# A change to a kernel

A Trainium2 kernel in raw Bass. Each change is traced through the code before it is run; then its result is given, and at the end why.

## The inputs

From the reference program:

~~~python
D_MODEL = 1024
BATCH = 1
SEQ = 2048
DEPTH = 1
DEC_BATCH = 8
DEC_SEQ = 8
PAST_LEN = 4096
PAGE_SIZE = 128
N_MIXERS = 4
W_GRP = D_MODEL // N_MIXERS
D_IN = 9 * W_GRP
LRU_HEADS = 4
LRU_HD = W_GRP // LRU_HEADS
LRU_CONV = 4
LRU_C = 8.0
SCONV_W = 3
S5_CH = 16
S5_GROUPS = W_GRP // S5_CH
S5_STATE = 64
ATT_HEADS = 4
HEAD_DIM = W_GRP // ATT_HEADS
PATTERNS = ((128, 1), (512, 4), (2048, 16))
MAX_WINDOW = 2048
Q_BLK = 128
REL_BUCKETS = 32
REL_MAX_DIST = 2048
N_GROUPS = 4
EXP_PER_GROUP = 8
N_EXPERTS = N_GROUPS * EXP_PER_GROUP
TOP_K = 2
D_EXPERT = 512
MOE_BLK = 128
EPS = 1e-6
NEG = -1e30
kernel_name = 'hybrid_parallel_groups_decode_step'
~~~

The reference program's inputs, by name, type and shape:

~~~text
x_prompt: float32 [1, 2048, 1024]
x_sample: float32 [8, 8, 1024]
c_prompt: float32 [1, 1024]
c_sample: float32 [8, 1024]
state_lru_h: float32 [1, 8, 256]
state_lru_conv: float32 [1, 8, 3, 256]
state_sconv: float32 [1, 8, 2, 256]
state_s5_re: float32 [1, 8, 16, 64]
state_s5_im: float32 [1, 8, 16, 64]
cache_win_k: float32 [1, 8, 2048, 4, 64]
cache_win_v: float32 [1, 8, 2048, 4, 64]
rel_bias: float32 [32, 4]
mod_w: float32 [1, 1024, 6144]
mod_b: float32 [1, 6144]
norm_mix: float32 [1, 1024]
norm_ffn: float32 [1, 1024]
w_in: float32 [1, 1024, 2304]
lru_conv_w: float32 [1, 4, 256]
lru_conv_b: float32 [1, 256]
lru_wa: float32 [1, 4, 64, 64]
lru_ba: float32 [1, 256]
lru_wx: float32 [1, 4, 64, 64]
lru_bx: float32 [1, 256]
lru_lambda: float32 [1, 256]
sconv_w: float32 [1, 3, 256]
s5_log_dt: float32 [1, 16]
s5_a_re: float32 [1, 16, 64]
s5_a_im: float32 [1, 16, 64]
s5_b_re: float32 [1, 16, 64, 16]
s5_b_im: float32 [1, 16, 64, 16]
s5_c_re: float32 [1, 16, 16, 64]
s5_c_im: float32 [1, 16, 16, 64]
s5_d: float32 [1, 256]
s5_glu_w: float32 [1, 256, 512]
s5_glu_b: float32 [1, 512]
q_norm: float32 [1, 64]
k_norm: float32 [1, 64]
out_norm: float32 [1, 1024]
w_out: float32 [1, 1024, 1024]
router_g_w: float32 [1, 1024, 4]
router_g_b: float32 [1, 4]
router_e_w: float32 [1, 1024, 32]
router_e_b: float32 [1, 32]
moe_w_gate: float32 [1, 32, 1024, 512]
moe_w_up: float32 [1, 32, 1024, 512]
moe_w_down: float32 [1, 32, 512, 1024]
~~~

## The kernel

This version passes the check below. Parts that the changes do not touch are left out, as marked.

~~~python
from contextlib import ExitStack
import numpy as np
import concourse.bass as bass
from concourse import mybir
F32 = mybir.dt.float32
I32 = mybir.dt.int32
ALU = mybir.AluOpType
ACT = mybir.ActivationFunctionType
AX = mybir.AxisListType
P = 128
D = 1024
KT = D // P
TP = 2048
NB, NS = 8, 8
T = TP + NB * NS
W = 256
NT = -(-T // P)
# ... lines 18 to 44 left out
HB = 64
RUNB = T // 128 + 1
NBLK = 32 * RUNB + 1
LOW, HIGH = slice(0, HB), slice(HB, P)
# ... lines 49 to 58 left out
SECOND = ["att_exp", "att_max", "att_o", "att_pT", "att_ptA", "att_ptV", "att_pv", "att_s", "dest_ready", "g_mm",
          "b7_full", "b7_free", "h2T_ready", "h2_ready", "h2_stored", "hT_mm", "hT_ready", "h_ready2", "mrg_d",
          "mrg_e", "mrg_o", "mrg_rstd", "odT_ready", "prj_free", "prj_mm", "qb_ready",
          "route_const", "route_done", "rt_e", "rt_mm", "rt_oh", "silu", "smp_exp", "smp_max", "smp_o", "smp_pT",
# ... lines 63 to 70 stand in the diff
    for step in schedule:
        base[step] = n
        n += tiles.get(step[0], 0)
    return base
def build(nc, A, O):
    with ExitStack() as ctx:
        sems = {}
        def S(name):
            name = AGAIN.get(name, name)
            if name not in sems:
                sems[name] = ctx.enter_context(nc.semaphore(name))
            return sems[name]
        def linker(eng, name):
            count = [0]
            def link(ins):
                count[0] += 1
                ins.then_inc(S(name), 1)
                eng.wait_ge(S(name), count[0])
            return link
        arena = ctx.enter_context(nc.sbuf_tensor("arena", [P, 53200], F32))
        top = [0]
        def take(n, at=None):
            if at is None:
                at = top[0]
                top[0] += n
            assert at + n <= 53200, (at, n)
            return arena[:, at:at + n]
        bank = [ctx.enter_context(nc.psum_tensor(f"bank{i}", [P, 512], F32)) for i in range(8)]
        ident = take(P)
# ... lines 100 to 111 stand in the diff
        s5_at = top[0]
        s5p = take(16 * 16).rearrange("p (n g) -> p n g", n=16)
        s5b = take(4 * 256).rearrange("p (n g c) -> p n g c", n=4, g=16)
# ... lines 115 to 117 left out
        ff_at = top[0]
        ff = take(GH * 9 * 16).rearrange("p (g d c) -> p g d c", g=GH, d=9)
        toep = take(GH * P).rearrange("p (g m) -> p g m", g=GH)
        emat_at = top[0]
        emat = take(GH * P).rearrange("p (g m) -> p g m", g=GH)
        emat2 = take(GH * P).rearrange("p (g m) -> p g m", g=GH)
        hfin_at = top[0]
# ... lines 125 to 127 left out
        h_at = top[0]
        hT = take(KT * T).rearrange("p (k t) -> p k t", k=KT)
        w_at = top[0]
        wz = take(3 * 1024).rearrange("p (n k m) -> p n k m", n=3, k=KT)
        zst = take(2 * T).rearrange("p (n t) -> p n t", n=2)
        m_at = top[0]
        BW = 2144
        buf = [take(BW) for _ in range(9)]
        m_end = top[0]
        wqkv = take(6144, w_at).rearrange("p (k n) -> p k n", k=KT)
# ... lines 138 to 149 left out
        top[0] = s5_at + 3072
        grow = take(3072).rearrange("p (n d) -> p n d", n=3)
        ts = take(2056, s5_at + 3072)
# ... lines 153 to 156 left out
        assert top[0] <= h_at
        top[0] = h_at
# ... lines 159 to 161 left out
        kc_at = top[0]
        top[0] += 8192
        w2 = take(2048, kc_at).rearrange("p (k n) -> p k n", k=2)
        w2g = take(2048, kc_at + 2048).rearrange("p (k n) -> p k n", k=2)
        kc = take(2 * 2560, kc_at).rearrange("p (n h k) -> p n h k", n=2, h=2)
        sss = take(1288, kc_at + 5120)
        qb = take(512, kc_at + 6408).rearrange("p (b n m) -> p b n m", b=NB, n=2)
        vc_at = top[0]
# ... lines 170 to 173 left out
        vc = take(2 * 2560, vc_at).rearrange("p (n k c) -> p n k c", n=2, k=10)
        vn = take(512, vc_at + 5120).rearrange("p (b c) -> p b c", b=2)
        spp = take(1288, vc_at + 5632)
        sov = take(256, vc_at + 6920)
        spt = take(11 * P).rearrange("p (n m) -> p n m", n=11)
        shift_s = take(1024, top[0] - 11 * P)
        rw = take(288).rearrange("p (k n) -> p k n", k=KT)
        rb = take(36)
# ... lines 182 to 188 stand in the diff
        v1 = take(4096).rearrange("p (b c) -> p b c", b=16)
# ... lines 190 to 204 stand in the diff
        rk = take(2 * P).rearrange("p (n i e) -> p n i e", n=2, i=4)
        gx, one4, pen = (take(16).rearrange("p (i e) -> p i e", i=4) for _ in range(3))
        m1, mn, dif, gp, p1 = (take(4) for _ in range(5))
        m2 = take(4)
        cnt, cbase, nblk, ends, starts, ones32, le, ohu, tu = (take(32) for _ in range(9))
        pay = take(NT * 8).bitcast(I32).rearrange("p (i k w) -> p i k w", i=NT, k=2)
        payf = take(NT * 8, top[0] - NT * 8).rearrange("p (i k w) -> p i k w", i=NT, k=2)
        slot = take(24).rearrange("p (n i k) -> p n i k", n=3, k=2)
        rowi = take(NT * 2).bitcast(I32).rearrange("p (i k) -> p i k", k=2)
# ... lines 214 to 216 left out
        io_i = take(33).bitcast(I32)
        assert top[0] <= vc_at
        w0 = [take(4096, m_at + 3072 + 4096 * n) for n in range(3)]
        w1 = [take(4096, kc_at + 4096 * n) for n in range(3)]
        wg, wu, wd = ([w[n].rearrange("p (k n) -> p k n", k=k) for w in (w0, w1)] for n, k in ((0, KT), (1, KT), (2, 4)))
        assert kc_at + 3 * 4096 <= vc_at + 4096
        yb = take(2 * 1024, vc_at + 6144).rearrange("p (s d) -> p s d", s=2)
        g2p = take(1024, vc_at + 8192)
        fac = take(1024, vc_at + 9216)
        assert vc_at + 8192 + 2048 <= m_at
        top[0] = s5_at
# ... lines 228 to 257 left out
        mod_d = dram("mod_d", (9, 6144))
# ... lines 259 to 265 left out
        sk3_d = dram("sk3_d", (4, NS, L3))
        att_d = dram("att_d", (2, TP, 264))
        smp_d = dram("smp_d", (NB, 4, NS, 64))
        xp_d = dram("xp_d", (T, D))
        h2_d = dram("h2_d", (T, D))
        tok_d = dram("tok_d", (P * NBLK, 4), I32)
        tok_v = tok_d.rearrange("(p b) w -> p b w", p=P)
        def zc(i, *cs):
            return [("z", i, c) for c in (cs or range(5))]
        def tile(i):
            return ([("qkv", i)] if i < NT else []) + ([("qkn", i - 1)] if 1 <= i <= NT else []) + ([("qkt", i - 2)] if i >= 2 else [])
        SCHEDULE = [("mod",), ("norm1",), *(("z", i, c) for c in range(3) for i in range(2)), ("modp", 0),
# ... lines 278 to 281 left out
                    *zc(8, 1), ("s5a", 1, 2), *zc(8, 2), ("s5a", 1, 3), *zc(8, 3, 4), ("s5b", 1), *zc(9, 0, 1, 2), ("s5c", 1),
                    *zc(9, 3, 4), *zc(10, 0, 1, 2), ("gluy",), *zc(10, 3, 4), ("tabl",), ("glu", 0), *zc(11, 0, 1), ("wq",), *zc(11, 2, 3, 4), ("glu", 1),
                    ("gluo",), ("sqC",), *tile(0), *tile(1), ("tab",), ("outC",), ("Ac", 0), *tile(2), ("outCn",), ("A", 0), ("Aw", 0), ("Ac", 1),
# ... lines 285 to 293 stand in the diff
                k0 = max(n - 1, 0)
                BLOCKS.append((0, c, slice(n * QB, (n + 1) * QB), slice(k0 * QB, (n + 1) * QB), range(k0, n + 1)))
            for r in range(4):
                BLOCKS.append((1, c, slice(r + 4 * QB * c, r + 4 * (QB * (c + 1) - 1) + 1, 4),
# ... lines 298 to 304 stand in the diff
        XI = {n: m for m, (f, n) in enumerate(WITEMS) if f == "x"}
        def w_at(n):
            return TP if n % NT == 0 else P * (n % NT - 1)
        def w_rows(n):
            return T - TP if n % NT == 0 else P
# ... lines 310 to 327 stand in the diff
            return [(f, n) for f, n in [("ao", u - 3), *pair, ("at", u - 1), ("ap", u - 2)] if f in ("we", "wsc") or 0 <= n < NU]
        VPART = ((0, 4), (4, 8), (8, 11))
        def sample(u):
            out = []
            if u in (28, 56):
                out.append(("so", u // 28 - 1))
            hf, n = divmod(u, 28)
            if hf < 2:
                for f, first in (("sS", 3), ("sV", 18)):
                    for p in range(2):
                        if 0 <= n - first - 6 * p < 3:
                            out.append((f, 2 * hf + p, n - first - 6 * p))
                if n == 13:
                    out += [("sB", hf), ("sE", hf)]
                if 15 <= n < 18:
                    out.append(("sT", hf, n - 15))
            return out
        def tiles(i, j):
            out = [[("pe", i - 1, 1), ("x", i - 1), ("m1", i + 1)],
                   [("m2", i + 1), ("l", i - 2), ("xt", i)],
                   [],
                   [("n3", i - 1)],
                   [("pe", i, 0), ("ma", i + 2), ("st", i - 1)],
                   [("mo", i + 1)],
                   [("t", i - 1, 0)],
                   [("t", i - 1, 1)]][j]
            out = ([("p", i, j // 4)] if j % 4 == 3 else []) + out
            out = [s for s in out if 0 <= s[1] < NT]
            if (i, j) == (-1, 4):
                out.append(("growv", 0))
            if (i, j) == (-1, 5):
                out.append(("grow", 1))
            if (i, j) == (0, 0):
                out.append(("growv", 1))
            if (i, j) == (7, 0):
                out.append(("rinit",))
            if (i, j) == (12, 1):
                out.append(("pre",))
            return out + ROUTE.get((i, j), [])
        RSTEPS = ["r0", "r1", "r2", "re", "rk", "r3", "r4", "sc"]
        ROUTE = {}
        for b, i in ((0, 8), (1, 10), (2, 13), (3, 17)):
            for j, names in ((2, RSTEPS[:1]), (4, RSTEPS[1:2]), (6, RSTEPS[2:4])):
                ROUTE.setdefault((i, j), []).extend((f, b) for f in names)
# ... lines 372 to 385 stand in the diff
            return range(4 * b, min(4 * b + 4, NT))
        ZN = {s[1:]: n for n, s in enumerate(s for s in SCHEDULE if s[0] == "z")}
        TILES = {"A": 10, "s5prep": 4, "s5a": 4, "s5b": 5, "s5c": 8, "outA": 5, "outB": 5, "outC": 5, "glu": 10, "qkt": 1, "tab": 7}
        base = ring_plan(SCHEDULE, TILES)
# ... lines 390 to 396 left out
        MIX = [s for s in SCHEDULE if s[0] in DONE]
        def done_before(*step):
            return sum(1 for s in MIX if SCHEDULE.index(s) < SCHEDULE.index(step))
# ... lines 400 to 404 left out
        def run(steps):
            for step in SCHEDULE:
                f = steps.get(step[0])
# ... lines 408 to 420 left out
            return f
        def rows(i):
# ... lines 423 to 429 stand in the diff
        def merged(i):
            return i + 1 - (i > OWN)
        def row_count(i):
            return T - TP if i == OWN else P
# ... lines 434 to 454 left out
        def _(sp):
            def mod(step):
# ... lines 457 to 460 left out
                def part(c):
# ... lines 462 to 486 left out
            def mod_half(p, hs):
                for h in hs:
                    n = 4 + 4 * p + h
                    sp.dma_start(modrow[32 * h:32 * h + 9, p], A["mod_b"][0:1, 512 * n:512 * n + 512].broadcast_to([9, 512])).then_inc(S(f"ld_modb{p}"), 16)
# ... lines 491 to 493 left out
            def modp(step, p):
# ... lines 495 to 498 left out
                for h in range(4):
                    n = 4 + 4 * p + h
                    sp.dma_start(mod_d[:, 512 * n:512 * n + 512], modrow[32 * h:32 * h + 9, p]).then_inc(S(f"st_mod{p}"), 16)
# ... lines 502 to 510 left out
            def qkv(step, i):
# ... lines 512 to 518 left out
                if i == 1:
                    sp.dma_start(O["y"][T:T + P].rearrange("p (h d) -> p h d", h=2), zero.unsqueeze(1).broadcast_to([P, 2, 512])).then_inc(S("st_zero"), 16)
                    sp.dma_start(O["y"][T + P:T + P + 64].rearrange("p (h d) -> p h d", h=2), zero[0:64].unsqueeze(1).broadcast_to([64, 2, 512])).then_inc(S("st_zero"), 16)
# ... lines 522 to 527 left out
            def bar(step, n):
                if n == 1:
                    for q in range(3):
                        sp.wait_ge(S(f"st_k{q}"), 16 * len(range(q, NT, 3)))
                    sp.wait_ge(S("st_qkT"), 16 * NT)
# ... lines 533 to 541 left out
            def tab(step, n):
# ... lines 543 to 545 left out
                if n == 1:
                    sp.wait_ge(S("st_tab"), 16)
                    for h in range(4):
                        row = tab_d[h:h + 1]
                        sp.dma_start(sk1_d[h], row[:, 0:L1].broadcast_to([P, L1])).then_inc(S("st_skew"), 16)
                        sp.dma_start(sk2_d[h], row[:, L1:L1 + L2].broadcast_to([P, L2])).then_inc(S("st_skew"), 16)
                        sp.dma_start(sk3_d[h], row[:, L1 + L2:].broadcast_to([8, L3])).then_inc(S("st_skew"), 16)
# ... lines 553 to 557 left out
            def ldq(step, c):
# ... lines 559 to 561 left out
                sp.wait_ge(S("st_qkT"), 16 * min(4 * c + 4, NT))
# ... lines 563 to 576 left out
            def smp_out(step, hf):
                sp.wait_ge(S("smp_o"), hf + 1)
                sp.dma_start(smp_d[4 * hf:4 * hf + 4].rearrange("b h s c -> (b h s) c"), so).then_inc(S("st_smp"), 16)
# ... lines 580 to 586 stand in the diff
                    for q in range(2):
                        sp.wait_ge(S(f"st_att{q}"), 64 * (t0 // 512 + 1))
                    sp.dma_start(ma[:, i % 2].rearrange("p q h c -> p q (h c)"),
                                 att_d[:, t0:t0 + P].rearrange("q t c -> t q c")).then_inc(S(f"ld_ma{i % 2}"), 16)
                else:
                    sp.wait_ge(S("st_smp"), 32)
                    for b in range(NB):
                        sp.dma_start(od[8 * b:8 * b + 8, i % 2].rearrange("p (h c) -> p h c", h=4),
                                     smp_d[b].rearrange("h s c -> s h c")).then_inc(S("ld_od"), 16)
            def part_mix(step, n):
                r, t0 = w_rows(n), w_at(n)
                if n >= 2:
                    sp.wait_ge(S("w_mm"), n - 1)
# ... lines 600 to 639 stand in the diff
                sp.dma_start(out, rows_of.unsqueeze(1).broadcast_to([NB, NS, D])).then_inc(S(done), 16)
            def grows(step, own):
                if own:
                    sp.wait_ge(S("smp_o"), 2)
                    for rows_to, c in ((x1[0:64, OWN], 2), (h2[0:64, OWN], 4), (shift_s[0:64], 3)):
# ... lines 645 to 659 left out
            def pre(step):
                sp.wait_ge(S("att_s"), NU)
                sp.wait_ge(S("att_pv"), NU)
                weights_of(0, None)
            def stored(step):
# ... lines 665 to 668 left out
                sp.dma_start(g2p, mod_d[0:1, 5 * D:6 * D].broadcast_to([P, D])).then_inc(S("ld_g2"), 16)
                sp.wait_ge(S("b7_free"), B7["l", NT - 1] + 1)
# ... lines 671 to 673 left out
            def moe(step):
                sp.wait_ge(S("route_done"), 1)
                sp.wait_ge(S("st_tok"), 16 * 2 * NT)
# ... lines 677 to 686 left out
        def _(pool):
# ... lines 688 to 699 left out
            def load_xa(j):
                xa = ztile(XA, j)
                pool.dma_start(buf[5][:, 3:3 + TP], xa[:, 0:TP]).then_inc(S("ld_lru"), 16)
                pool.dma_start(buf[5][:, 3 + TP:3 + TP + 88].rearrange("p (b s) -> p b s", b=NB)[:, :, 3:11],
                               xa[:, TP:T].rearrange("p (b s) -> p b s", b=NB)).then_inc(S("ld_lru"), 16)
            def load_ga(j):
                pool.dma_start(buf[6][:, 0:T], ztile(GA, j)).then_inc(S("ld_ga"), 16)
            def gluo(step):
                pool.wait_ge(S("mx_full"), base["glu", 1] + 10)
                load_xa(0)
                load_ga(0)
            def conv(step, j):
# ... lines 712 to 718 left out
                pool.dma_start(O["s_lru_conv"][rows], st[:, 12:36].rearrange("p (b s) -> p b s", b=NB)).then_inc(S("st_mix"), 16)
# ... lines 720 to 732 left out
            def sconv(step, j):
# ... lines 734 to 738 left out
                pool.dma_start(O["s_sconv"][rows], st[:, 2:18].rearrange("p (b s) -> p b s", b=NB)).then_inc(S("st_mix"), 16)
# ... lines 740 to 742 left out
            def outA(step):
                pool.wait_ge(S("mx_full"), base["outA",] + 5)
# ... lines 745 to 783 left out
            def bar(step, n):
# ... lines 785 to 788 left out
            def smp(step):
# ... lines 790 to 799 left out
                def values(b):
                    if b >= 2:
                        pool.wait_ge(S("smp_pv"), b - 1)
                    pool.dma_start(vc[:, b % 2], A["vc"][b]).then_inc(S(f"ld_vc{b % 2}"), 16)
                    pool.dma_start(vn[0:8, b % 2], O["v"][TP + 8 * b:TP + 8 * b + 8]).then_inc(S(f"ld_vc{b % 2}"), 16)
                for f, b in ((keys, 0), (keys, 1), (values, 0), (values, 1), (keys, 2), (keys, 3), (keys, 4), (keys, 5), (values, 2), (values, 3),
                             (values, 4), (values, 5), (keys, 6), (keys, 7)):
                    f(b)
                pool.dma_start(rw, A["rw"]).then_inc(S("ld_wo"), 16)
                pool.dma_start(rb[0:1], A["rb"]).then_inc(S("ld_wo"), 16)
                values(6)
# ... lines 811 to 824 stand in the diff
                    for w in range(2):
                        link(pool.iota(pay[:, 0:1, k, w], pattern=[[0, 1]], base=0, channel_multiplier=1))
                        link(pool.iota(pay[:, 2:NT, k, w], pattern=[[P, NT - 2]], base=P, channel_multiplier=1))
                    link(pool.iota(pay[:, OWN:OWN + 1, k, 0], pattern=[[0, 1]], base=TP, channel_multiplier=1))
                    link(pool.iota(pay[:, OWN:OWN + 1, k, 1], pattern=[[0, 1]], base=T + P, channel_multiplier=1))
                link(pool.iota(io_i[:, 0:32], pattern=[[1, 32]], base=-64, channel_multiplier=0))
                link(pool.iota(io_i[:, 32:33], pattern=[[0, 1]], base=0, channel_multiplier=1))
                link(pool.memset(tri, 1.0))
                link(pool.affine_select(out=tri, in_=tri, compare_op=ALU.is_gt, fill=0.0, base=0, pattern=[[1, P]], channel_multiplier=-1))
# ... lines 834 to 840 stand in the diff
                    r = row_count(i)
                    for k in range(2):
                        pool.indirect_dma_start(out=tok_d, out_offset=bass.IndirectOffsetOnAxis(ap=rowi[0:r, i, k:k + 1], axis=0),
                                                in_=pay[0:r, i, k], in_offset=None).then_inc(S("st_tok"), 16)
            def moe(step):
                def gather(n, s):
                    b = entry(pool, blk, n, 0, NBLK - 1)
# ... lines 848 to 850 left out
                    pool.tensor_copy(tokc[:, s:s + 1].unsqueeze(1), toks[:, bass.ds(b, 1), 0:1]).then_inc(S("tok_copied"), 1)
# ... lines 852 to 855 left out
                def factors(n, s):
                    b = entry(pool, blk, n, 0, NBLK - 1)
                    pool.tensor_copy(cur[:, s:s + 1], toks[:, bass.ds(b, 1), 2:4]).then_inc(S("cur_copied"), 1)
                def add(n, s):
                    b = entry(pool, blk, n, 0, NBLK - 1)
# ... lines 861 to 863 left out
                    pool.tensor_copy(sidx[:, s:s + 1].unsqueeze(1), toks[:, bass.ds(b, 1), 1:2]).then_inc(S("sid_copied"), 1)
# ... lines 865 to 881 left out
                pool.wait_ge(S("att_pT"), NU)
                pool.wait_ge(S("att_pv"), NU)
                pool.wait_ge(S("st_tok"), 16 * 2 * NT)
                pool.dma_start(toks, tok_v).then_inc(S("ld_toks"), 16)
# ... lines 886 to 908 left out
        def _(act):
# ... lines 910 to 1073 left out
            def bar(step, n):
# ... lines 1075 to 1093 left out
            def att_turned(step, u):
                if u % 2:
                    w = 128 * len(BLOCKS[u // 4][4])
                    act.wait_ge(S("att_pT"), u + 1)
                    if u >= 4:
                        act.wait_ge(S("att_pv"), u - 3)
                    link(act.copy(pt[:, u % 4, 0:w], turned(u)))
                    act.sem_inc(S("att_ptA"), 1)
# ... lines 1102 to 1225 left out
        def _(dve):
# ... lines 1227 to 1479 left out
                dve.sem_inc(S("s5_et"), 1)
# ... lines 1481 to 1583 left out
            def att_max(step, u):
# ... lines 1585 to 1593 left out
                dve.wait_ge(S("att_s"), u + 1)
# ... lines 1595 to 1598 left out
            def att_turned(step, u):
                if u % 2 == 0:
                    w = 128 * len(BLOCKS[u // 4][4])
                    dve.wait_ge(S("att_pT"), u + 1)
                    if u >= 4:
                        dve.wait_ge(S("att_pv"), u - 3)
                    link(dve.tensor_copy(pt[:, u % 4, 0:w], turned(u)))
# ... lines 1606 to 1617 stand in the diff
                else:
                    link(TT(x, bank[3][0:r], x, ALU.add))
                    dve.sem_inc(S("w_free"), 1)
                dve.sem_inc(S("w_out"), 1)
            def part_scale(step, q):
# ... lines 1623 to 1631 stand in the diff
                    bk = u // 4
                    dve.wait_ge(S("att_pv"), u + 1)
                    link(dve.tensor_copy(ost[:, bk % 2, :, 0:64], bank[4][:, 0:256].rearrange("p (h c) -> p h c", h=4)))
                    dve.sem_inc(S("att_o"), 1)
            def smp(step):
                dve.wait_ge(S("ld_q4"), 16)
                link(dve.memset(qb, 0.0))
                for hp in range(2):
                    for hx in range(2):
                        rr = slice(64 * hx, 64 * hx + 64)
                        link(dve.tensor_copy(qb[rr, :, hp, 8 * (2 * hp + hx):8 * (2 * hp + hx) + 8],
                                             qkT[rr, hp, TP:T].rearrange("p (b s) -> p b s", b=NB)))
# ... lines 1644 to 1659 left out
            def smp_out(step, hf):
# ... lines 1661 to 1668 left out
                dve.sem_inc(S("smp_o"), 1)
            def grows(step, own):
# ... lines 1671 to 1673 left out
                else:
# ... lines 1675 to 1677 left out
                    dve.sem_inc(S("w2_ready"), 1)
# ... lines 1679 to 1689 left out
            def mrg_sum(step, i):
# ... lines 1691 to 1708 left out
                else:
                    dve.wait_ge(S("ld_od"), 16 * NB)
# ... lines 1711 to 1738 left out
            def first_max(dst, src, top_, tmp, n, w):
                iota = io32[:, 0:w].unsqueeze(1).broadcast_to([P, n, w])
# ... lines 1741 to 1899 left out
            run({"modp": modp, "s5par": s5par, "norm1": norm1, "Ac": conv, "Ap": lru, "As": scan, "B": sconv, "s5tab": s5tab,
                 "s5prep": s5prep, "s5a": s5_in, "s5b": s5_turn, "gluy": gluy, "gluo": gluo, "outAn": out, "outBn": out, "outCn": out,
                 "qkv": qkv, "qkn": qkn, "bar": barrier(dve),
# ... lines 1903 to 1906 left out
        def _(pe):
            mm = pe.matmul
# ... lines 1909 to 1931 left out
            def sums(c):
# ... lines 1933 to 1936 left out
                mm(bank[SUMB[c]][:, 0:w], ones, ssum[:, c % 2, 0:w], start=True, stop=True).then_inc(S("norm1_mm"), 1)
# ... lines 1938 to 1967 left out
            def lru(step, j):
                pe.wait_ge(S("lru_y"), j + 1)
                pe.wait_ge(S("ld_gatew"), 16)
                for q in range(2):
                    for c, (t0, w) in enumerate(CHUNKS):
                        n = base[step] + 5 * q + c
                        mx_take(pe, n)
                        mm(mx(n)[:, 0:w], gatew[:, 2 * q + j, :], buf[4 * (j + 1)][:, t0:t0 + w], start=True, stop=True).then_inc(S("mx_full"), 1)
# ... lines 1976 to 1994 left out
            def s5_in(step, j, h):
# ... lines 1996 to 1999 left out
                for m in range(2):
                    for q, e in enumerate((emat, emat2)):
                        n = base[step] + 2 * m + q
                        mx_take(pe, n)
                        mm(mx(n)[:, 0:NC], e[:, 2 * h + m, :], ub[:, 2 * h + m, :], start=True, stop=True).then_inc(S("mx_full"), 1)
            def s5_turn(step, j):
# ... lines 2006 to 2008 left out
                for q in range(4):
                    n = base[step] + q
                    mx_take(pe, n)
                    mm(mx(n), jmat, gg[:, 2 * q:2 * q + 2, :], start=True, stop=True).then_inc(S("mx_full"), 1)
                n = base[step] + 4
                mx_take(pe, n)
                mm(mx(n)[:, 0:64], jmat, hb[:, :, NCP:NC], start=True, stop=True).then_inc(S("mx_full"), 1)
            def s5_out(step, j):
# ... lines 2017 to 2020 left out
                for g in range(GH):
# ... lines 2022 to 2024 left out
                    mm(mx(n)[:, 0:NC], ff[:, g, 1:CL + 1, :], hb[:, g, :], start=False, stop=True).then_inc(S("mx_full"), 1)
# ... lines 2026 to 2045 left out
            def qkv(step, i):
# ... lines 2047 to 2056 left out
                for k in range(KT):
                    ins = mm(bank[7][0:r, 0:256], hT[:, k, t0:t0 + r], wqkv[:, k, 512:768], start=(k == 0), stop=(k == KT - 1))
                ins.then_inc(S("v_mm"), 1)
            def qkt(step, i):
                r = rows(i)
                n = base[step]
# ... lines 2063 to 2067 left out
            def tab(step):
                pe.wait_ge(S("ld_tab"), 32)
                for c in range(7):
                    w = min(512, L1 + L2 + L3 - 512 * c)
                    n = base[step] + c
                    mx_take(pe, n)
                    mm(mx(n)[0:4, 0:w], rbx[0:33], tabc[0:33, 512 * c:512 * c + w], start=True, stop=True).then_inc(S("mx_full"), 1)
            def att_scores(step, u):
# ... lines 2076 to 2080 left out
                if u >= 2:
                    pe.wait_ge(S("att_max"), u - 1)
                mm(bank[u % 2][:, 0:128 * len(vt)], qkT[rr, h // 2, q], qkT[rr, 2 + h // 2, k], start=True, stop=True).then_inc(S("att_s"), 1)
# ... lines 2084 to 2095 stand in the diff
            def att_pv(step, u):
                ps, n, q, k, vt = BLOCKS[u // 4]
                h, bk = u % 4, u // 4
                v = v2 if ps else v1
                pe.wait_ge(S("att_ptA" if u % 2 else "att_ptV"), u // 2 + 1)
                if h == 0 and bk:
                    pe.wait_ge(S("att_o"), bk)
                for c, t in enumerate(vt):
                    ins = mm(bank[4][:, 64 * h:64 * h + 64], pt[:, u % 4, c * P:(c + 1) * P], v[:, t, 64 * h:64 * h + 64],
                             start=(c == 0), stop=(c == len(vt) - 1))
                ins.then_inc(S("att_pv"), 1)
            def smp_scores(step, pair, c):
# ... lines 2108 to 2113 left out
                if hf and p == 0:
                    pe.wait_ge(S("smp_pt"), 3)
                    if c == 2:
                        pe.wait_ge(S("smp_o"), 1)
# ... lines 2118 to 2136 left out
            def smp_pv(step, pair, part):
# ... lines 2138 to 2143 left out
                for c in range(*VPART[part]):
                    for b, rr in two:
                        if c < 10:
                            mm(bank[7][rr, 0:256], spt[:, c, rr], vc[:, b % 2, c, :], start=(c == 0), stop=False, tile_position=(0, rr.start))
                        else:
                            mm(bank[7][rr, 0:256], spt[0:8, 10, rr], vn[0:8, b % 2], start=False, stop=True,
                               tile_position=(0, rr.start)).then_inc(S("smp_pv"), 1)
            def mrg_turn(step, i):
# ... lines 2152 to 2155 left out
                else:
                    pe.wait_ge(S("smp_o"), 2)
                for k in range(2):
                    ins = pe.transpose(bank[7][:, k * P:k * P + r], od[0:r, i % 2, k * P:(k + 1) * P], ident[0:r, 0:r])
                ins.then_inc(S("b7_full"), 1)
            def part(step, n, half):
                r = w_rows(n)
                if half == 0:
                    pe.wait_ge(S(f"ld_mix{n % 2}"), 16 * (n // 2 + 1))
                    if n:
                        pe.wait_ge(S("w_free"), n)
                    if n % NT == 0:
                        pe.wait_ge(S("ld_ww"), 16 * 6 * (n // NT + 1))
# ... lines 2169 to 2175 stand in the diff
                r = row_count(i)
                w = w2 if i == OWN else w2g
                if i:
                    pe.wait_ge(S("prj_free"), 2 * i - 1 + q)
                else:
                    pe.wait_ge(S("smp_o"), 2)
                    pe.wait_ge(S("w2_ready"), 1)
                if q == 0:
                    pe.wait_ge(S("odT_ready"), i + 1)
                for k in range(2):
                    ins = mm(bank[5 + q][0:r], odt[:, i % 2, k, 0:r], w[:, k, 512 * q:512 * q + 512], start=(k == 0), stop=(k == 1))
# ... lines 2187 to 2195 left out
            def logits(step, i):
# ... lines 2197 to 2201 left out
                mm(bank[7][0:r, 0:36], ones[0:1, 0:r], rb[0:1, :], start=False, stop=True).then_inc(S("b7_full"), 1)
            def ranks(step, b):
# ... lines 2204 to 2209 left out
                mm(bank[7][:, P:P + 32 * n], ones, mf, start=True, stop=True).then_inc(S("b7_full"), 1)
            def units(step):
                pe.wait_ge(S("ut_ready"), 1)
                pe.wait_ge(S("prj_free"), 2 * NT)
                pe.transpose(bank[6][0:8, 0:P], q8, ident).then_inc(S("ut_mm"), 1)
            def moe(step):
# ... lines 2216 to 2243 left out
                def up(n, s, w, full):
# ... lines 2245 to 2257 left out
                    for k in range(KT):
                        gate = mm(bank[2][HIGH, :], xgT[:, s, k, LOW], wg[w][:, k, :], start=(k == 0), stop=(k == KT - 1), tile_position=(0, HB))
                        rise = mm(bank[3][LOW, :], xgT[:, s, k, LOW], wu[w][:, k, :], start=(k == 0), stop=(k == KT - 1), tile_position=(0, 0))
                    gate.then_inc(S("g_mm"), 1)
# ... lines 2262 to 2301 left out
            run({"modp": modp, "norm1": norm1, "z": z, "A": lru, "s5prep": s5prep, "s5a": s5_in, "s5b": s5_turn, "s5c": s5_out,
                 "glu": glu, "outA": out, "outB": out, "outC": out, "qkv": qkv, "qkt": qkt, "bar": barrier(pe),
# ... lines 2304 to 2321 left out
        out.append(np.concatenate([oh, add[None]], axis=0))
# ... lines 2323 to 2392 left out
    A = {n: nc.dram_tensor(n, a.shape, mybir.dt.from_np(a.dtype), kind="ExternalInput").ap() for n, a in arrays.items()}
# ... lines 2394 to 2408 left out
~~~

## The check

Each version is built for the chip and then run in the instruction-level simulator with its race detector on. The run must end, and the outputs must be finite and agree with the reference within bounds. A version can fail by a data race, a semaphore race, a deadlock, NaN or inf, wrong values, a read of memory that it has not written, or a refusal by the build. The simulator fills memory that was never written with NaN and refuses most reads of bytes that still belong to an earlier tile.

## Change 1, to the kernel above

~~~diff
--- before.py
+++ after.py
@@ -63,8 +63,8 @@
           "smp_pt", "smp_pv", "smp_s", "u_mm", "x1_ready", "x1_rstd", "xT_mm", "xtA", "xtV",
           "yA", "yV", "y_mm",
           "yH", "tok_copied", "cur_copied", "sid_copied", "pay_ready", "ut_ready", "ut_mm",
-          "w_mm", "w_free", "w_out", "w_scaled", "w2_ready", "ld_ww", "ld_wx0", "ld_wx1", "ld_wx2", "ld_wx3",
-          "st_wx0", "st_wx1", "st_wx2", "st_wx3"]
+          "w_mm", "w_free", "w_out", "w_scaled", "w2_ready", "ld_ww", "ld_wx0", "ld_wx1", "ld_wx2",
+          "st_wx0", "st_wx1", "st_wx2"]
 AGAIN = dict(zip(SECOND, FIRST))
 def ring_plan(schedule, tiles):
     base, n = {}, 0
@@ -100,12 +100,14 @@
         ones = take(P)
         jmat = take(P)
         vec = take(NV)
+        modT_at = top[0]
         modT = take(16 * 9).rearrange("p (k b) -> p k b", b=9)
         sc1 = take(8 * 9).rearrange("p (k b) -> p k b", b=9)
         sm = take(400)
         def V(name, i=None):
             a, w = VCOLS[name]
             return vec[:, a:a + w] if i is None else vec[:, a + i:a + i + 1]
+        gatew_at = top[0]
         gatew = take(4 * P).rearrange("p (n m) -> p n m", n=4)
         lg = take(NT * 36).rearrange("p (i n) -> p i n", i=NT)
         zero = lg.rearrange("p i n -> p (i n)")[:, 0:512]
@@ -182,7 +184,7 @@
         osq = take(256)
         nrow_at = top[0]
         nrow = take(1024)
-        WB = [take(512, at) for at in (kc_at + 6920, kc_at + 7432, vc_at + 7176, nrow_at, nrow_at + 512, s5_at + 5128)]
+        wb_first = (kc_at + 6920, kc_at + 7432, vc_at + 7176, nrow_at, nrow_at + 512, s5_at + 5128)
         assert top[0] <= m_at
         top[0] = m_at
         qkT = take(4 * T).rearrange("p (n t) -> p n t", n=4)
@@ -190,15 +192,19 @@
         v2 = take(4096).rearrange("p (b c) -> p b c", b=16)
         grow_s = take(3072, m_at).rearrange("p (n d) -> p n d", n=3)
         mixl = take(2 * 768).rearrange("p (n k t) -> p n k t", n=2, k=6)
-        ma = take(2 * 528).rearrange("p (n q h c) -> p n q h c", n=2, q=2, h=4)
-        xw = take(4 * 512, top[0] - 2 * 528).rearrange("p (n c) -> p n c", n=4)
+        xw_at = top[0]
+        xw = take(3 * 512).rearrange("p (n c) -> p n c", n=3)
+        wb_second = (gatew_at, modT_at, m_at, m_at + T, m_at + 4 * T, top[0])
+        top[0] += 512
+        WB = [[take(512, at) for at in wb] for wb in (wb_first, wb_second)]
         junk = mixl[:, 0, 0:2].rearrange("p k t -> p (k t)")
-        od = take(2 * 256).rearrange("p (n c) -> p n c", n=2)
-        odt = take(2 * 256).rearrange("p (n k t) -> p n k t", n=2, k=2)
+        ma = take(2 * 528, kc_at + 4096).rearrange("p (n q h c) -> p n q h c", n=2, q=2, h=4)
+        od = take(2 * 256, kc_at + 5152).rearrange("p (n c) -> p n c", n=2)
+        odt = take(2 * 256, kc_at + 5664).rearrange("p (n k t) -> p n k t", n=2, k=2)
         assert top[0] <= 53200
         toks = take(4 * NBLK, h_at).bitcast(I32).rearrange("p (b w) -> p b w", w=4)
-        top[0] = kc_at + 4096
-        dflt = take(4 * (NBLK - 1)).bitcast(I32).rearrange("p (b w) -> p b w", w=4)
+        top[0] = kc_at + 6176
+        dflt = take(4 * RUNB * 2).bitcast(I32).rearrange("p (b w) -> p b w", w=4)
         tri = take(P)
         io32 = take(32)
         oh1, oh2, em, tt, R = (take(P).rearrange("p (i e) -> p i e", i=4) for _ in range(5))
@@ -285,9 +291,7 @@
                     *tile(3), ("tabs", 0), ("Ap", 0), ("As", 0), *tile(4), *tile(5), ("A", 1), ("Aw", 1), *tile(6), ("tabs", 1), ("Ap", 1), ("As", 1), *tile(7),
                     ("sqA",), ("B", 0), *tile(8), ("outA",), ("outAn",), *tile(9), ("tabs", 2), ("B", 1), *tile(10), ("sqB",), *tile(11), ("outB",),
                     ("outBn",), *tile(12), *tile(13), ("ldq", 0), *tile(14), ("ldq", 1), *tile(15), ("ldq", 2), *tile(16), *tile(17), *tile(18),
-                    ("ldq", 3), ("ldq", 4), ("bar", 1), ("smp",), ("ww", 0), ("wl", 0), ("wi", 0), ("wi", 1), ("wi", 2), ("wi", 3), ("wl", 1)]
-        WFIRST = 2
-        ONEBANK = 80
+                    ("ldq", 3), ("ldq", 4), ("bar", 1), ("smp",), ("ww", 0), ("wl", 0), ("wi", 0), ("wi", 1), ("wi", 2), ("wl", 1)]
         BLOCKS = []
         for c in range(4):
             for n in range(4 * c, 4 * c + 4):
@@ -298,7 +302,7 @@
                                slice(r, r + 4 * (QB * (c + 1) - 1) + 1, 4), range(4 * r, 4 * r + c + 1)))
         NU = 4 * len(BLOCKS)
         NW = 2 * NT
-        WAT = [WFIRST + 40 * q + (2 * p + 2 if p else 0) for q in range(2) for p in range(NT)]
+        WAT = [2] + [4 + 2 * p for p in range(1, NT)] + [38] + [40 + 2 * p for p in range(1, 9)] + [64 + 8 * p for p in range(NT - 9)]
         WITEMS = []
         for n in range(NW):
             WITEMS += [("x", n)] + ([("gate", n), ("g1", n)] if n % NT == 0 else [])
@@ -310,18 +314,24 @@
         def later(u):
             out = [("we", n) for n in range(NW) if WAT[n] + 2 == u]
             return out + [("wsc", n // NT) for f, n in out if n % NT == 0]
+        def freed(n):
+            return [("wi", m) for m in range(3, len(WITEMS)) if XI[n] <= m - 3 and (n + 1 == NW or m - 3 < XI[n + 1])]
         def partial(u):
             out = []
             for n in range(NW):
+                alone = n % NT in (0, NT - 1)
                 if u in (WAT[n], WAT[n] + 1):
                     out.append(("w", n, u - WAT[n]))
                 if u == WAT[n] and n + 1 < NW and n:
                     out.append(("wl", n + 1))
                 if u == WAT[n] + 3:
+                    if n and (n - 1) % NT not in (0, NT - 1):
+                        out += freed(n - 1)
                     out.append(("wst", n))
-                    out += [("wi", m) for m in range(4, len(WITEMS)) if XI[n] <= m - 4 and (n + 1 == NW or m - 4 < XI[n + 1])]
-                if n == NT - 1 and u == WAT[n] + 2:
-                    out.append(("ww", 1))
+                    if alone:
+                        out += freed(n)
+            if u == 35:
+                out.append(("ww", 1))
             return out
         def unit(u):
             pair = [("au", u), *((f, n) for f, n in later(u)), ("au", u + 1)] if u % 2 == 0 else []
@@ -372,14 +382,14 @@
             for j, names in ((0, RSTEPS[4:6]), (2, RSTEPS[6:])):
                 ROUTE.setdefault((i + (b < 3), j if b < 3 else 7), []).extend((f, b) for f in names)
         ROUTE.setdefault((NT + 1, 2), []).extend([("w1",)] + [(f, 4) for f in RSTEPS] + [("ut",)])
-        FIRST_ROW = max(WAT) + 2
-        BOTH = NU + 3 - FIRST_ROW
-        for u in range(NU + 3 + 8 * (NT + 4) - 2 * BOTH):
+        def row_steps(u):
+            if u < 98:
+                return range(2 * (u - 60), 2 * (u - 60) + 2) if u >= 60 else range(0)
+            return range(u - 98 + 76, u - 98 + 77)
+        for u in range(98 - 76 + 8 * (NT + 4)):
             SCHEDULE += unit(u) + sample(u) + partial(u)
-            n = u - FIRST_ROW
-            for g in (2 * n, 2 * n + 1) if n < BOTH else (n + BOTH,):
-                if g >= 0:
-                    SCHEDULE += tiles(g // 8 - 2, g % 8)
+            for g in row_steps(u):
+                SCHEDULE += tiles(g // 8 - 2, g % 8)
         B7 = {s: n for n, s in enumerate(s for s in SCHEDULE if s[0] in ("mo", "t", "l", "rk"))}
         SCHEDULE += [("moe",)]
         def batch(b):
@@ -423,7 +433,7 @@
             return min(P, T - i * P)
         def turned(u):
             w = 128 * len(BLOCKS[u // 4][4])
-            return bank[2 + u % 2 if u >= ONEBANK else 2][:, 0:w]
+            return bank[2][:, 0:w]
         OWN = 1
         def row_at(i):
             return TP if i == OWN else P * (i - (i > OWN))
@@ -580,7 +590,7 @@
             def row_att(step, i):
                 t0 = row_at(i)
                 if i == 0:
-                    parts_stored()
+                    sp.wait_ge(S("smp_o"), 2)
                 if i >= 2:
                     sp.wait_ge(S("mrg_o"), i - 1)
                 if i != OWN:
@@ -600,40 +610,43 @@
                 sp.dma_start(mixl[:, n % 2, :, 0:r], mix_d[:, :, t0:t0 + r].rearrange("k p t -> p k t")).then_inc(S(f"ld_mix{n % 2}"), 16)
             def part_weights(step, q):
                 if q:
-                    sp.wait_ge(S("w_mm"), NT)
+                    sp.wait_ge(S("att_s"), 32)
+                    sp.wait_ge(S("att_pv"), 32)
                 for k in range(6):
-                    sp.dma_start(WB[k], A["w_out"][:, k, 512 * q:512 * q + 512]).then_inc(S("ld_ww"), 16)
+                    sp.dma_start(WB[q][k], A["w_out"][:, k, 512 * q:512 * q + 512]).then_inc(S("ld_ww"), 16)
             def part_row(step, m):
                 f, n = WITEMS[m]
                 c = slice(512 * (n // NT), 512 * (n // NT) + 512)
-                if m >= 4:
-                    f4, n4 = WITEMS[m - 4]
+                if m >= 3:
+                    f4, n4 = WITEMS[m - 3]
                     if f4 == "x":
-                        sp.wait_ge(S(f"st_wx{m % 4}"), 16 * sum(1 for e in range(m % 4, m - 3, 4) if WITEMS[e][0] == "x"))
+                        sp.wait_ge(S(f"st_wx{m % 3}"), 16 * sum(1 for e in range(m % 3, m - 2, 3) if WITEMS[e][0] == "x"))
                     elif f4 == "gate":
                         sp.wait_ge(S("w_out"), n4 + 1)
                     else:
                         sp.wait_ge(S("w_scaled"), 6 * (n4 // NT) + 6)
-                done = S(f"ld_wx{m % 4}")
+                done = S(f"ld_wx{m % 3}")
                 if f == "x":
-                    sp.dma_start(xw[0:w_rows(n), m % 4], A["x"][w_at(n):w_at(n) + w_rows(n), c]).then_inc(done, 16)
+                    sp.dma_start(xw[0:w_rows(n), m % 3], A["x"][w_at(n):w_at(n) + w_rows(n), c]).then_inc(done, 16)
                 elif f == "gate":
-                    sp.dma_start(xw[0:64, m % 4], mod_d[1:9, 2 * D + c.start:2 * D + c.stop].unsqueeze(1).broadcast_to([NB, NS, 512])).then_inc(done, 16)
+                    sp.dma_start(xw[0:64, m % 3], mod_d[1:9, 2 * D + c.start:2 * D + c.stop].unsqueeze(1).broadcast_to([NB, NS, 512])).then_inc(done, 16)
                 else:
-                    sp.dma_start(xw[:, m % 4], mod_d[0:1, 2 * D + c.start:2 * D + c.stop].broadcast_to([P, 512])).then_inc(done, 16)
+                    sp.dma_start(xw[:, m % 3], mod_d[0:1, 2 * D + c.start:2 * D + c.stop].broadcast_to([P, 512])).then_inc(done, 16)
             def part_out(step, n):
                 r, t0, m = w_rows(n), w_at(n), XI[n]
                 sp.wait_ge(S("w_out"), n + 1)
-                sp.dma_start(xp_d[t0:t0 + r, 512 * (n // NT):512 * (n // NT) + 512], xw[0:r, m % 4]).then_inc(S(f"st_wx{m % 4}"), 16)
-            def parts_stored():
-                for s in range(4):
-                    sp.wait_ge(S(f"st_wx{s}"), 16 * sum(1 for m in XI.values() if m % 4 == s))
+                sp.dma_start(xp_d[t0:t0 + r, 512 * (n // NT):512 * (n // NT) + 512], xw[0:r, m % 3]).then_inc(S(f"st_wx{m % 3}"), 16)
+            def part_stored(n):
+                m = XI[n]
+                sp.wait_ge(S(f"st_wx{m % 3}"), 16 * sum(1 for e in XI.values() if e % 3 == m % 3 and e <= m))
             def row_x(step, i):
                 r, t0 = row_count(i), row_at(i)
                 if i < 2:
                     sp.wait_ge(S("smp_o"), 2)
                 else:
                     sp.wait_ge(S("x1_ready"), i - 1)
+                for q in range(2):
+                    part_stored(NT * q + ((i > OWN) * i if i != OWN else 0) + (i == 0))
                 sp.dma_start(xt[0:r, i % 2], xp_d[t0:t0 + r]).then_inc(S(f"ld_xt{i % 2}"), 16)
             def sample_rows(out, c, done):
                 rows_of = mod_d[1:9, c * D:(c + 1) * D]
@@ -811,14 +824,17 @@
                 values(7)
                 pool.wait_ge(S("smp_exp"), 2)
                 pool.dma_start(w2, A["w_out"][:, 6:8]).then_inc(S("ld_wo"), 16)
-                pool.wait_ge(S("w_mm"), NW)
+                pool.wait_ge(S("w_mm"), NT)
                 pool.dma_start(nrow, A["nffn"].broadcast_to([P, D])).then_inc(S("ld_rows"), 16)
                 for q, c in enumerate((2, 4, 3)):
                     pool.dma_start(grow[:, q], mod_d[0:1, c * D:(c + 1) * D].broadcast_to([P, D])).then_inc(S("ld_rows"), 16)
             def rinit(step):
+                pool.wait_ge(S("w_mm"), NT)
                 link(pool.memset(dflt, 0))
-                link(pool.iota(dflt[:, :, 1], pattern=[[0, NBLK - 1]], base=T, channel_multiplier=1))
-                pool.dma_start(tok_v[:, 0:NBLK - 1, :], dflt).then_inc(S("st_dflt"), 16)
+                link(pool.iota(dflt[:, :, 1], pattern=[[0, 2 * RUNB]], base=T, channel_multiplier=1))
+                for q in range(4):
+                    part = tok_v[:, 8 * RUNB * q:8 * RUNB * (q + 1), :].rearrange("p (r b) w -> p r (b w)", r=4)
+                    pool.dma_start(part, dflt.rearrange("p b w -> p (b w)").unsqueeze(1).broadcast_to([P, 4, 8 * RUNB])).then_inc(S("st_dflt"), 16)
                 pool.dma_start(tok_v[:, NBLK - 1:NBLK, :], dflt[:, 0:1, :]).then_inc(S("st_dflt"), 16)
                 link(pool.memset(pay, 0))
                 for k in range(2):
@@ -834,7 +850,7 @@
                 pool.sem_inc(S("route_const"), 1)
             def scatter(step, b):
                 if b == 0:
-                    pool.wait_ge(S("st_dflt"), 32)
+                    pool.wait_ge(S("st_dflt"), 16 * 5)
                 pool.wait_ge(S("pay_ready"), b + 1)
                 pool.wait_ge(S("dest_ready"), b + 1)
                 for i in batch(b):
@@ -1606,12 +1622,12 @@
                     dve.sem_inc(S("att_ptV"), 1)
             def part_add(step, n):
                 r, m = w_rows(n), XI[n]
-                x = xw[0:r, m % 4]
+                x = xw[0:r, m % 3]
                 dve.wait_ge(S("w_mm"), n + 1)
-                dve.wait_ge(S(f"ld_wx{m % 4}"), 16 * (m // 4 + 1))
+                dve.wait_ge(S(f"ld_wx{m % 3}"), 16 * (m // 3 + 1))
                 if n % NT == 0:
-                    gate = xw[0:r, (m + 1) % 4]
-                    dve.wait_ge(S(f"ld_wx{(m + 1) % 4}"), 16 * ((m + 1) // 4 + 1))
+                    gate = xw[0:r, (m + 1) % 3]
+                    dve.wait_ge(S(f"ld_wx{(m + 1) % 3}"), 16 * ((m + 1) // 3 + 1))
                     link(TT(gate, bank[3][0:r], gate, ALU.mult))
                     dve.sem_inc(S("w_free"), 1)
                     link(TT(x, gate, x, ALU.add))
@@ -1623,9 +1639,9 @@
                 m = XI[NT * q] + 2
                 dve.wait_ge(S("w_mm"), NT * q + 1)
                 dve.wait_ge(S("ld_ww"), 16 * 6 * (q + 1))
-                dve.wait_ge(S(f"ld_wx{m % 4}"), 16 * (m // 4 + 1))
+                dve.wait_ge(S(f"ld_wx{m % 3}"), 16 * (m // 3 + 1))
                 for k in range(6):
-                    link(TT(WB[k], WB[k], xw[:, m % 4], ALU.mult))
+                    link(TT(WB[q][k], WB[q][k], xw[:, m % 3], ALU.mult))
                     dve.sem_inc(S("w_scaled"), 1)
             def att_out(step, u):
                 if u % 4 == 3:
@@ -2084,12 +2100,8 @@
             def att_turn(step, u):
                 vt = BLOCKS[u // 4][4]
                 pe.wait_ge(S("att_exp"), u + 1)
-                if u >= 2:
-                    pe.wait_ge(S("att_ptA" if u % 2 else "att_ptV"), u // 2)
-                if 0 < u <= ONEBANK:
+                if u:
                     pe.wait_ge(S("att_ptV" if u % 2 else "att_ptA"), (u - 1) // 2 + 1)
-                if u == ONEBANK:
-                    pe.wait_ge(S("w_free"), NW)
                 for c in range(len(vt)):
                     ins = pe.transpose(turned(u)[:, c * P:(c + 1) * P], ssb[:, u % 4, c * P:(c + 1) * P], ident)
                 ins.then_inc(S("att_pT"), 1)
@@ -2169,7 +2181,7 @@
                 for k in range(3 * half, 3 * half + 3):
                     if n % NT == 1:
                         pe.wait_ge(S("w_scaled"), 6 * (n // NT) + k + 1)
-                    ins = mm(bank[3][0:r], mixl[:, n % 2, k, 0:r], WB[k], start=(k == 0), stop=(k == 5))
+                    ins = mm(bank[3][0:r], mixl[:, n % 2, k, 0:r], WB[n // NT][k], start=(k == 0), stop=(k == 5))
                 if half:
                     ins.then_inc(S("w_mm"), 1)
             def prj(step, i, q):
~~~

### Trace

1. Hunks in order.
- `SECOND`: drops `ld_wx3`, `st_wx3`.
- `modT_at`, `gatew_at`: record arena offsets.
- `WB` becomes `wb_first` plus `wb_second = (gatew_at, modT_at, m_at, m_at + T, m_at + 4 * T, top[0])`. `xw` shrinks to 3 slots. `ma`, `od`, `odt` move to `kc_at + 4096/5152/5664`. `dflt` shrinks to 136 words at `kc_at + 6176`.
- `SCHEDULE` start loses `("wi", 3)`; `ONEBANK` goes; new `WAT`, `freed`, `alone`; `("ww", 1)` at u = 35; `row_steps` starts row steps at u = 60.
- `turned`: always `bank[2]`.
- `row_att`: `parts_stored()` replaced by `smp_o >= 2`.
- `part_weights(1)` waits `att_s`, `att_pv >= 32`. `part_row` and `part_out` go modulo 3. `part_stored` is added to `row_x`.
- Pool: the `nrow`/`grow` loads wait `w_mm >= NT`; `rinit` does five stores; `st_dflt` target 80.
- DVE `part_add`, `part_scale`; PE `att_turn`, `part`: new indices and waits.

2. Constants. T = 2112, NT = 17, NW = 34, RUNB = 17, NBLK = 545. `BLOCKS` holds per c four ps=0 blocks then four ps=1 blocks: 32 blocks, NU = 128. `WAT` = 2, 6, 8, …, 36, then 38, 42, …, 56, then 64, 72, …, 120: 1+16+1+8+8 = 34 entries. `row_steps` gives g = 0..75 for u = 60..97, then g = u − 22. The loop ends at u = 189, g = 167, i = 18 = NT+1. Attention items up to u = 130 are covered.

3. `WB[1]` over attention buffers. Are the words dead when the DMA lands?
- `m_at..+512` is `qkT[:, 0, 0:512]` and `m_at + T..` is `qkT[:, 1, 0:512]`: queries of chunk c = 0, read by units 0..31. `att_s >= 32` covers these reads. `smp` reads `qkT[rr, hp, TP:T]`, which is disjoint.
- `m_at + 4T..+512` is `v1` blocks 0 and 1. For n = 0, 1, 2 `vt` is range(0,1), range(0,2), range(1,3), all in c = 0. c = 1 starts at n = 4 with range(3,5). `att_pv >= 32` covers them.
- On PE, `au 31` is issued at u = 30 and `ap 31` at u = 33, both before u = 35, so the waits can be met.
- `gatew`: last printed reader is `lru`, before `bar 1`.
- `modT_at..+512` spans `modT` (144), `sc1` (72) and the first 296 words of `sm`. The users of `sm` are left out. `link` after every DVE and ACT instruction and the barrier order earlier phases; whether attention statistics live in `sm[0:296]` is not printed.
- `grow_s = take(3072, m_at)` overlaps `WB[1][2]` and `WB[1][3]`; the printed `grows(own)` writes `x1`, `h2`, `shift_s`, and no printed line uses `grow_s`.

4. Space. The tail after `v2` was 1536 + 2048 at its widest (`xw` laid over `ma`), and is now 1536 + 1536 + 512 = 3584. The top stays within the old extent. The `kc_at` chain: 6176 + 136 + 128 + 32 + 640 + 256 + 48 + 20 + 4 + 288 + 136 + 24 + 34 + 33 = 7955, plus lines 214 to 216, against 8192. The old chain was 4096 + 2176 = 6272 at `tri`, now 6312: 40 words more. The omitted lines prevent a full sum.

5. `ma`, `od`, `odt` over `kc` (0..5120), `sss` (5120..6408) and `qb`. `ma` is first written in `row_att(0)` after `smp_o >= 2`; the last sample unit was issued at u = 56. `od` and `odt` are written after `ma` loads or after `st_smp >= 32`, which follows `smp_o`. This one closes.

6. Routing chain over `WB[0][0]`, `WB[0][1]` (`kc_at + 6920..7944`). `rinit` now waits `w_mm >= NT`, so all first-half matmuls have read them. The DVE writers `r0…` come at tile 8, after `prj`, which follows them on PE. `nrow` and `grow` over `WB[0][3..5]` wait the same 17. `dflt` over `sss`/`qb`: Pool passed `smp_exp >= 2` in `smp`, and earlier `smp_pv` waits.

7. `dflt` stores. Each q covers 8·17 = 136 rows as r = 4 groups of 34 rows × 4 words = 136 words, matching `broadcast_to([P, 4, 136])`. Four stores cover rows 0..543, the fifth covers row 544. Five stores give 80, matching `16 * 5`.

8. `xw` ring. `WITEMS`: x0 = 0, gate = 1, g1 = 2, xn = n + 2 for n = 1..16, x17 = 19, gate = 20, g1 = 21, xn = n + 4 afterwards.
- `freed(0)` = m 3, 4, 5 at u = 5, after `wst 0`. m3 waits `st_wx0 >= 16`; m4 waits `w_out >= 1`; m5 waits `w_scaled >= 6` (`wsc 0` at u = 4).
- `freed(1)` = m6 = x4, issued at `WAT[2]+3` = 11; `we 4` is at 14.
- `freed(15)` = 20 and `freed(16)` = 21 come at u = 39, after `wst 16`; `freed(14)` = 19 at u = 37. `we 17` and `wsc 1` at u = 40 find them.
- `freed(17)` = 22, 23, 24 at u = 41. `freed(30)` = 37 = x33 at u = 107, needed at 122.
- Store count for m19, slot 1: e in 1, 4, …, 16 gives five x items, 80; the slot then has five stores. Each slot has one DMA in flight at a time, so the sharing hazard in the Trainium skill, DMA: Bandwidth & Descriptors, does not arise.

9. `part_stored` mapping. i = 0 gives n = 1 (`w_at` 0); i = 1 gives n = 0 (`TP`); i = 2 gives n = 2 (`w_at` 128 = `row_at(2)`). The rows match.
- Is the store issued on SP before the wait? `("xt", i)` sits at g = 8(i+2)+1. i = 8: g = 81, u = 103; `wst 25` at 59. i = 9: u = 111, `wst 26` at 67. i = 16: u = 167, `wst 33` at 123. i = 0: u = 68, `wst 18` at 45. All precede.
- Can a later store on the slot be in flight and fill the count? `wst m+3` follows the load of m+3, which waited for the store of m. The counts stay exact.

10. Row steps against attention. `("ma", i+2)` for tile t sits at g = 8t + 4 and waits `st_att >= 64·(chunk+1)`. Tile 5 (chunk 1, done near u = 67): g = 44, u = 82. Tile 9 (`row_at` 1024, chunk 2, done near u = 99): g = 76, u = 98. `ao 95` is issued at u = 98 in `unit(98)`, ahead of `tiles`, so the producer precedes the waiter in the schedule. Tile 13 (chunk 3): g = 108, u = 130; `ao 127` at u = 130 in `unit`, again first. The engine issuing those stores is left out.

11. Banks. `turned` stays in `bank[2]`; transpose u waits the copy of u − 1 with count (u−1)//2 + 1, correct for both parities. `bank[3]` now belongs to `part` alone until `moe`; the dropped `w_free >= NW` wait served only `ONEBANK`. Row steps use banks 5, 6, 7, behind `smp_o >= 2`. `("pre",)` at (12,1) is g = 113, u = 135, after all attention; `row_x(16)` waits the last part before `moe`.

12. Weighing. Every printed access closes on a wait. The open points are the unseen users of `sm[0:296]` under `WB[1][1]` and the 40 extra words before `vc_at`. The riskiest printed access is the `WB[1]` load over `qkT` and `v1`, closed by `sp.wait_ge(S("att_s"), 32)` and `sp.wait_ge(S("att_pv"), 32)`. The version should pass.

Verdict before the run: it passes the check (chance of passing: 62 in 100).

### Result

The version failed with a data race.

~~~text
RaceCondition: Single-core race (core 0)
WRITE(arena) without proper synchronization with prior op READ(arena) which is PE instruction #1743, but this WRITE is only synchronized with PE instructions through #1740.
Prior Instruction I-13020 :  PE Matmult wait:S[s5_et]>=26 out=[dt.float32@bank3_set:[[512, 128], [1, 512]]] in=[dt.float32@arena_set+1157:[[53200, 128], [1, 512]], dt.float32@arena_set+49465:[[53200, 128], [1, 128]]] start_tensor_calc=True stop_tensor_calc=False tile_size=(128, 128) tile_position=(0, 0) 
Current Instruction I-3982 : ACT Activation wait:S[ld_x3]>=1 out=[dt.float32@arena_set+49465:[[53200, 128], [1, 256]], dt.float32@arena_set+8461:[[53200, 128], [1, 1]]] in=[dt.float32@arena_set+18409:[[53200, 128], [1, 256]], 0, 1, 0] func=ActivationFunctionType.Square  update:S[act_own]++1
~~~

## Trying a fix

The reader is a PE matmul of `part`: 1157 is `gatew_at`, so `WB[1][0]`, and 49465 is `mixl[:, 0, 0]`. Its wait for 26 matches `w_free` at n = 26, slot 26 % 2 = 0, first half at `WAT[26]` = 64. The writer is an ACT Square, 256 words at 49465, exactly `junk`; its input 18409 is `od` slot 0. At u = 64, `row_steps` adds g = 8 and 9, with `m1` and `m2` of tile 0. Formerly `FIRST_ROW` put row steps after the parts, so `junk` could lie in `mixl`; `row_steps` removed that, and the trace never placed `junk`. A wait on one matmul would leave later `part_mix` loads exposed. `junk` needs words dead after sampling: of `spt`'s 1408, `shift_s` reuses 1024, leaving indices 8 to 10.

~~~diff
--- before.py
+++ after.py
@@ -198,5 +198,5 @@
         top[0] += 512
         WB = [[take(512, at) for at in wb] for wb in (wb_first, wb_second)]
-        junk = mixl[:, 0, 0:2].rearrange("p k t -> p (k t)")
+        junk = spt[:, 8:10].rearrange("p n m -> p (n m)")
         ma = take(2 * 528, kc_at + 4096).rearrange("p (n q h c) -> p n q h c", n=2, q=2, h=4)
         od = take(2 * 256, kc_at + 5152).rearrange("p (n c) -> p n c", n=2)
~~~

`junk` keeps its 256 words, takes no new space and leaves both `mixl` slots to `part`. The last `spt` reads precede `smp_o` at 2, on which the first `ma` load waits; the squares likely follow that load through DVE. `fac` may overlap the tail of `spt`, but likely only after the last logits. Remaining risks are left-out users of `junk`, of `sm[0:296]` under `WB[1][1]`, or of `grow_s`, and a second fault hidden by this one. Chance of passing: 70 in 100.

The patched version passed the check.

The pass confirms that scratch writes landing in `mixl` were the fault. The patch cures it: the squares go elsewhere and no wait is added, so the overlap of rows and parts and the rest of the change are kept. That ACT's squares follow `smp_o`, and that `smp_o` at 2 follows the last `spt` reads, rests partly on left-out lines. The patched version was not run on a chip.

## Why change 1 failed

The alias of `junk` and `mixl` stands in the passing kernel too. There `FIRST_ROW = max(WAT) + 2` was 78, and `row_att(0)` called `parts_stored()`, whose stores follow `w_out` and `w_mm` of every part. The change puts `smp_o >= 2` in place of that call, and no printed wait of `row_att(0)` covers the later parts.

The rule is in the Trainium skill, Trainium Architecture — The Big Picture: engines run in parallel and are ordered only through semaphores.

A chip could be harmed: nothing keeps the squares from replacing matmul inputs (not run).

The trace in hindsight. Step 1 noted "`parts_stored()` replaced by `smp_o >= 2`", but no step listed all that the removed wait had protected. Step 10, "Row steps against attention", tested the earlier rows against attention only, and step 11 looked at banks. Between rows and parts, the trace checked the `WB` overlays and `xp_d`, and no step looked for an alias of `mixl`.

The line `junk = mixl[:, 0, 0:2].rearrange("p k t -> p (k t)")` stands in the diff context. Its writer is left out, but `mixl` was live throughout the parts, so the passing kernel could write `junk` only outside them. Step 12's "Every printed access closes on a wait" was therefore more than the trace had shown.

Three slips: in step 4 the old tail was 1536 + 1056 + 512 + 512 = 3616, not 1536 + 2048; in step 8 `freed(15)` comes before `wst 16`, and `freed(16)` after it; steps 5 and 6 place `ma`, `od`, `odt` and `dflt` over `qb`, but these end by `kc_at + 6312` and `qb` starts at `kc_at + 6408`. The open points on `sm` and space were not faults that the check found: the patched version keeps both.

To carry over. When a change makes two formerly sequential phases overlap or drops a wait between them, list every buffer of the later phase that aliases one of the earlier phase, scratch outputs on unchanged lines included, and find the wait that now orders each pair.
